# A change to a kernel

A Trainium2 kernel in raw Bass. Each change is traced through the code before it is run; then its result is given, and at the end why.

## The inputs

From the reference program:

~~~python
D_MODEL = 1024
BATCH = 1
SEQ = 256
DEPTH = 2
D_MLSTM = D_MODEL
N_MLSTM_HEADS = 4
MLSTM_HEAD_DIM = D_MLSTM // N_MLSTM_HEADS
D_CONV = D_MODEL
N_CONV_GROUPS = 8
D_MIX = D_MLSTM + D_CONV
D_IN_PROJ = 2 * D_MLSTM + 2 * D_CONV
MLSTM_CONV_K = 4
CONFORMER_CONV_K = 31
CHUNK = 128
D_FF = 4 * D_MODEL
N_ADA = 6
EPS = 1e-6
DEPTH_2 = 1
MEM_LEN = 256
RMS_EPS = 1e-6
NEG_INF = -1e30
FORCE = 1e6
POOL_WINDOWS = (2, 4, 8, 16)
POOL_GROUPS = len(POOL_WINDOWS)
POOL_GROUP_DIM = D_MODEL // 8
POOL_WIDTH = POOL_GROUPS * POOL_GROUP_DIM
NSA_HEADS = 16
NSA_KV_HEADS = 4
NSA_GROUP = NSA_HEADS // NSA_KV_HEADS
HEAD_DIM = 64
NSA_WIDTH = NSA_HEADS * HEAD_DIM
KV_WIDTH = NSA_KV_HEADS * HEAD_DIM
CMP_LEN = 32
CMP_STRIDE = 16
SEL_BLOCK = 64
N_SELECT = 16
WINDOW = 512
NSA_Q_BLOCK = 64
X_HEADS = 4
X_HEAD_DIM = 128
X_WIDTH = X_HEADS * X_HEAD_DIM
N_BUCKETS = 32
MAX_DISTANCE = 128
PEER_HEADS = 8
N_KEYS = 128
N_EXPERTS = N_KEYS * N_KEYS
PEER_QDIM = 256
PEER_HALF = PEER_QDIM // 2
def setup_inputs(seed=0):
    out = dict(first_inputs(seed))
    for name, value in second_inputs(seed + 1).items():
        if name != "x":
            out[name + "_2"] = value
    return out
def setup_inputs(seed=0):
    import zlib
    import numpy as np
    out = dict(_drawn_inputs(seed))
    spreads = {}
    factors = {'b_conv_m': 5.224,
     'g_mh': 3.716,
     'b_dw': 3.966,
     'g_cn': 2.967,
     'b_cn': 8.0,
     'pe_k_2': 64.0,
     'g_mem_2': 8.0,
     'g_ffn_2': 5.874,
     'rel_bias_2': 3.061,
     'pool_scale_2': 3.895}
    for name, (base, spread) in spreads.items():
        noise = np.random.default_rng([zlib.crc32(name.encode()), seed]).standard_normal(out[name].shape)
        drawn = base * np.exp(spread * noise) if base else spread * noise
        out[name] = __import__('jax').numpy.asarray(drawn.astype(out[name].dtype))
    for name, factor in factors.items():
        out[name] = (out[name] * factor).astype(out[name].dtype)
    return out
~~~

## The kernel

This version passes the check below. Parts that the changes do not touch are left out, as marked.

~~~python
from contextlib import ExitStack
import concourse.bass as bass
import numpy as np
from concourse import mybir
ALU = mybir.AluOpType
ACT = mybir.ActivationFunctionType
AX = mybir.AxisListType
F32 = mybir.dt.float32
U32 = mybir.dt.uint32
P = 128
T = 256
D = 1024
CT = D // P
# ... lines 14 to 16 left out
FF = 4 * D
# ... lines 18 to 21 left out
SLOT = 2048
# ... lines 23 to 30 left out
B_CONV_M, G_MH, B_DW, G_CN, B_CN = 80, 88, 96, 104, 112
# ... lines 32 to 36 left out
NCMP = (T - CMP_LEN) // CMP_STRIDE + 1
# ... lines 38 to 40 left out
PH, TOPK = 8, 16
# ... lines 42 to 45 left out
SLOTS = 2 * PH * TOPK
SINGLES = SLOTS - 8
GROUPS = [(m, BATCH) for m in range(0, SINGLES, BATCH)] + [(m, 1) for m in range(SINGLES, SLOTS)]
WEIGHED = {n: [] for n in range(SLOTS)}
# ... lines 50 to 52 left out
QUERY_AT = {h: 2 * TOPK * (h - AHEAD) + (8 if h > AHEAD else 20) if h >= AHEAD else 0 for h in range(1, PH)}
SCORES_AT = {h: QUERY_AT[h] + (10 if h >= AHEAD else 6) for h in range(1, PH)}
RETRIEVED = {u: [TOPK * (u - AHEAD) + k for k in (3, 7, 11)] for u in range(4, 2 * PH)} | {1: [4, 5, 6], 2: [13, 15, 17], 3: [22, 26, 30]}
# ... lines 56 to 83 left out
def job_columns(a, name, l, j):
# ... lines 85 to 90 left out
    if name in ("q0", "q1", "q2", "q3"):
        starts = [512 + 256 * int(name[1]) + HD * (r + 2 * hf) for r in range(2) for hf in range(2)]
# ... lines 93 to 112 left out
def lay_out(a):
# ... lines 114 to 117 left out
    ada = np.concatenate([a["w_ada"][l].T for l in range(DEPTH)]).reshape(DEPTH * ADA_TILES, P, D)
    out["ada_first"] = ada[:ADA_FIRST].reshape(2, PAIRS, P, D).transpose(1, 2, 0, 3)
    out["ada_rest"] = ada[ADA_FIRST:].reshape(-1, 2, P, D).transpose(0, 2, 1, 3)
# ... lines 121 to 132 left out
        for lo in (0, HD):
# ... lines 134 to 160 left out
def build_program(nc, a, out):
    ctx = ExitStack()
    with ctx:
# ... lines 164 to 181 left out
        ada_in = cut(2048 * ADA_BUFS).rearrange("p (b m d) -> p b m d", b=ADA_BUFS, d=D)
# ... lines 183 to 211 left out
        h_tok = piece(8192, 2048).rearrange("p (s d) -> p s d", s=2)
# ... lines 213 to 216 left out
        uv = [piece(lo, 2 * D) for lo in (4096, 6144, 14336, 16384, 18432, 22528, 12288, 20480, 24576, 10240, 26624)]
# ... lines 218 to 222 left out
        row_square = tmp[:, 2:4, :].rearrange("p c t -> p (c t)")
        aside = sb("aside", [P, SLOT + D])
        memT = aside[:, 0:SLOT].rearrange("p (c t) -> p c t", t=T)
        kxT = aside[:, SLOT:SLOT + D].rearrange("p (c t) -> p c t", t=T)
        g_fin = aside[:, SLOT:SLOT + D]
# ... lines 228 to 232 left out
        def small_piece(lo, n, rows=P):
# ... lines 234 to 260 left out
        ada_first = region[:, 0:16384].rearrange("p (j m d) -> p j m d", j=PAIRS, d=D)
# ... lines 262 to 284 left out
        mstat = sb("mstat", [P, 2, 2])
        warm = sb("warm", [P, 1])
        top_v = small_piece(0, 64).rearrange("p (c k) -> p c k", k=TOPK)
        top_i = small_piece(64, 64).bitcast(U32).rearrange("p (c k) -> p c k", k=TOPK)
        top_f = small_piece(128, 64).rearrange("p (c k) -> p c k", k=TOPK)
        best = small_piece(192, 32).rearrange("p (c k) -> p c k", k=TOPK)
        pos = small_piece(224, 32).bitcast(U32).rearrange("p (c k) -> p c k", k=TOPK)
# ... lines 292 to 296 left out
        gate = small_piece(704, 256).rearrange("p (u k) -> p u k", k=TOPK)
        gsum = sb("gsum", [P, 2 * PH])
        v_mean = gsum[:, 8:16]
        dots = small_piece(960, 256).rearrange("p (u k) -> p u k", k=TOPK)
        wgt = small_piece(1216, 256).rearrange("p (u k) -> p u k", k=TOPK)
        query_late = [aside[:, 0:SLOT], first[:, 0:SLOT], small_piece(1536, SLOT)]
        iota16 = sb("iota16", [P, TOPK])
        bias_dram = nc.dram_tensor("bias_dram", (P, NH, 512), F32, kind="Internal").ap()
        pj = [ctx.enter_context(nc.psum_tensor(f"pj{i}", [P, 2, T], F32)) for i in range(2)]
        st = ctx.enter_context(nc.psum_tensor("st", [P, CT, T], F32))
        ms = [ctx.enter_context(nc.psum_tensor(f"ms{i}", [P, 2, T], F32)) for i in range(2)]
        sems = {}
        def sem(name):
            if name not in sems:
                sems[name] = ctx.enter_context(nc.semaphore(name))
            return sems[name]
# ... lines 313 to 330 left out
                elif name[:7] == "nsa_out":
                    MERGE_BANKS.append(banks % 2)
                    banks += 1
                else:
                    banks += 2 if name == "mix" else 1
                if k == 0:
                    banks += 1 if g == "x" else 2 * (s + 1)
            banks += 1
        MERGE_BANKS += [(banks + k) % 2 for k in range(4)]
        block = ctx.enter_context(nc.Block())
        @block.sync
        def _(sp):
            sp.dma_start(c_act, a["c"].partition_broadcast(P)).then_inc(sem("c_in"), 16)
            n = 0
            for what in EARLY:
                if what == "x":
                    sp.dma_start(xT[:, :, :], a["x_cols"]).then_inc(sem("x_in"), 16)
                elif what == "cols":
                    sp.dma_start(pc[:, :, :], a["cols"]).then_inc(sem("params_in"), 16)
                elif what == "ring":
                    sp.dma_start(ring[:, n, :], a["ring_w"][n]).then_inc(ring_full[n], 16)
                    n += 1
                else:
                    j = int(what[3:])
                    sp.dma_start(ada_first[:, j], a["ada_first"][j]).then_inc(sem(f"ada_first{j}"), 16)
            sp.wait_ge(sem("ada_used"), ADA_FIRST - 2)
            sp.dma_start(memtok, a["mem_2"][0].rearrange("(s p) d -> p s d", p=P)).then_inc(sem("mem_in"), 16)
            sp.dma_start(pc2[:, :], a["cols2"]).then_inc(sem("params2_in"), 16)
            sp.dma_start(pe_T[:, :, :], a["pe_cols"]).then_inc(sem("params2_in"), 16)
            def load_layer(l):
                if l:
                    sp.wait_ge(sem("head_done"), H * l)
                sp.dma_start(wqkv[:, :, :, :], a["wqkv"][l]).then_inc(sem("wqkv_in"), 16)
                sp.dma_start(wg[:, :, :], a["wg"][l]).then_inc(sem("wg_in"), 16)
                sp.wait_ge(sem("x_spread"), 2 * l + 1)
                sp.dma_start(wvT, a["wvT"][l].rearrange("p (c d) -> p c d", d=DH)).then_inc(sem("wg_in"), 16)
                sp.dma_start(bg[0:2 * H, :], a["b_gates"][l].rearrange("(g o) -> g o", o=1)).then_inc(sem("wg_in"), 16)
            for n, (name, l, j) in enumerate(jobs):
                if n >= RING:
                    sp.wait_ge(sem("slot_used"), n - RING + 1)
                    sp.dma_start(ring[:, n % RING, :], a["ring_w"][n]).then_inc(ring_full[n % RING], 16)
                if name == "w_in" and j == 3:
                    load_layer(l)
                elif name == "gm0":
                    sp.dma_start(query_late[0], a["query_late"][0]).then_inc(sem("late_in"), 16)
                elif name == "gm2":
                    sp.wait_ge(sem("x_ready"), 2 * DEPTH * CT)
                    sp.dma_start(query_late[1], a["query_late"][1]).then_inc(sem("late_in"), 16)
                elif name == "x_out1":
                    sp.wait_ge(sem("scores_kept"), 2 * G)
                    sp.wait_ge(sem("mix_kept"), 1)
                    sp.dma_start(query_late[2], a["query_late"][2]).then_inc(sem("late_in"), 16)
            sp.wait_ge(sem("scores_kept"), len(UNITS))
# ... lines 384 to 390 stand in the diff
        def _(pool):
            nc.gpsimd.memset(ident[:, :], 0.0).then_inc(sem("pool_c"), 1)
            nc.gpsimd.memset(causal[:, :, :], 0.0).then_inc(sem("pool_c"), 1)
            nc.gpsimd.memset(pick[:, :, :], 0.0).then_inc(sem("pool_c"), 1)
            nc.gpsimd.memset(to_row[:, :, :], 0.0)
            nc.gpsimd.memset(bg[:, :], 0.0)
            nc.gpsimd.memset(ones[:, :], 1.0)
            nc.gpsimd.memset(vwide[:, :], 0.0)
            nc.gpsimd.memset(eps_col[:, :], EPS)
            nc.gpsimd.memset(tiny_col[:, :], 1e-36)
            nc.gpsimd.memset(rows_at[:, :], 0.0)
            nc.gpsimd.memset(zrow[:, :], 0.0).then_inc(sem("pool_c"), 1)
            pool.wait_ge(sem("pool_c"), 4)
            nc.gpsimd.affine_select(out=ident[:, :], in_=ident[:, :], compare_op=ALU.not_equal, fill=1.0, base=0,
                                    pattern=[[-1, P]], channel_multiplier=1)
            nc.gpsimd.affine_select(out=causal[:, :, :], in_=causal[:, :, :], compare_op=ALU.is_ge, fill=NEG, base=0,
                                    pattern=[[-P, 2], [1, T]], channel_multiplier=-1)
            nc.gpsimd.affine_select(out=to_row[:, 0:CT - 1, :], in_=to_row[:, 0:CT - 1, :], compare_op=ALU.not_equal, fill=1.0, base=0,
                                    pattern=[[1, CT - 1], [-1, CT]], channel_multiplier=0)
            nc.gpsimd.affine_select(out=rows_at.rearrange("p (q c) -> p q c", q=2), in_=rows_at.rearrange("p (q c) -> p q c", q=2),
                                    compare_op=ALU.not_equal, fill=1.0, base=0, pattern=[[-1, 2], [-2, 32]], channel_multiplier=1)
            for n, at in enumerate((0, 40, 80, 120)):
                pool.wait_ge(sem("pool_c"), 4 + n)
                nc.gpsimd.affine_select(out=fold[:, :], in_=fold[:, :], compare_op=ALU.not_equal, fill=1.0, base=-at,
                                        pattern=[[-1, 2 * H]], channel_multiplier=1).then_inc(sem("pool_c"), 1)
            for n in range(4):
                i = nc.gpsimd.affine_select(out=pick[:, :, :], in_=pick[:, :, :], compare_op=ALU.not_equal, fill=1.0, base=-32 * n,
                                            pattern=[[-1, H], [0, P]], channel_multiplier=1)
                if n < 3:
                    i.then_inc(sem("pool_c"), 1)
                    pool.wait_ge(sem("pool_c"), 9 + n)
            i.then_inc(sem("consts"), 1)
            nc.gpsimd.memset(has[:, :], 1.0).then_inc(sem("pool_c"), 1)
            pool.wait_ge(sem("pool_c"), 12)
            nc.gpsimd.affine_select(out=has[:, :], in_=has[:, :], compare_op=ALU.is_ge, fill=0.0, base=-(CMP_LEN - 1),
                                    pattern=[[0, 1]], channel_multiplier=1)
            nc.gpsimd.iota(iota16[:, :], pattern=[[1, TOPK]], base=0, channel_multiplier=0,
                           allow_small_or_imprecise_dtypes=True).then_inc(sem("pool_c"), 1)
            pool.wait_ge(sem(f"ada_first{PAIRS - 1}"), 16)
            for n in range((DEPTH * ADA_TILES - ADA_FIRST) // 2):
                if n >= ADA_BUFS:
                    pool.wait_ge(sem("ada_used"), ADA_FIRST + 2 * (n - ADA_BUFS + 1))
                pool.dma_start(ada_in[:, n % ADA_BUFS], a["ada_rest"][n]).then_inc(sem(f"ada_full{n % ADA_BUFS}"), 16)
            pool.wait_ge(sem("head_done"), H * DEPTH)
            pool.dma_start(onehot[0:N_BUCKETS, :], a["onehot"]).then_inc(sem("bias_in"), 16)
            pool.dma_start(rel[0:N_BUCKETS, :], a["rel_bias_2"]).then_inc(sem("bias_in"), 16)
            pool.wait_ge(sem("mix_ready"), DEPTH * CT)
            pool.dma_start(wgn[:, :, :], a["wgn"]).then_inc(sem("wgn_in"), 16)
            pool.dma_start(wcmp[0], a["wcmp"][0]).then_inc(sem("wcmp_in"), 16)
            pool.wait_ge(sem("bias_rows"), 2)
            pool.dma_start(bias_dram.rearrange("p h u -> h p u"), bias_w[0:NH, :].unsqueeze(1).broadcast_to([NH, P, 512])).then_inc(sem("bias_out"), 16)
            pool.wait_ge(sem("bias_out"), 16)
            for s in range(2):
                n = P * (s + 1)
# ... lines 445 to 460 left out
            for n in range(2 * PH * TOPK):
                if n == 0 or n == 8:
                    pool.wait_ge(sem("ids_ready"), n // 8 + 1)
                elif n % TOPK == 0:
                    pool.wait_ge(sem("ids_ready"), n // TOPK + 2)
# ... lines 466 to 471 left out
                if n >= NBUF:
                    pool.wait_ge(sem("v_used"), n - NBUF + 1)
                if n >= SLOTS - 2:
# ... lines 475 to 480 left out
            for hf in range(2):
                for n in range(SLOTS - 2, SLOTS):
                    pool.wait_ge(sem("v_used"), n - NBUF + (3 if hf else 1))
                    i = 2 * hf + n % 2
                    nc.gpsimd.indirect_dma_start(
                        out=uv[n % NBUF][:, D * hf:D * hf + D], out_offset=None, in_=halves,
                        in_offset=bass.IndirectOffsetOnAxis(ap=half_ids[:, i:i + 1], axis=0)).then_inc(sem(f"uv_row{n % NBUF + 2 * hf}"), 16)
        @block.tensor
        def _(pe):
# ... lines 490 to 840 left out
            for m in range(2):
# ... lines 842 to 846 left out
                if m == 0:
                    pe.wait_ge(sem("cmp_kept"), 1)
                    for n in range(2):
                        lo, hi = 32 * n, 32 * n + 2 * NCMP
                        t = nc.tensor.transpose(ms[1 - n][:, 0, lo:hi], cmp_rows[lo:hi, :], ident[lo:hi, lo:hi])
# ... lines 852 to 884 left out
            acc = st.rearrange("p c t -> p (c t)").rearrange("p (s d) -> p s d", s=2)
            def turn_residual(s):
                pe.wait_ge(sem("scores_kept"), 8 + 2 * (1 - s))
                for c in range(CT):
                    i = nc.tensor.matmul(acc[:, s, P * c:P * c + P], xT[:, c, P * s:P * s + P], ident[:, :], start=(c % 4 == 0), stop=False)
# ... lines 890 to 906 left out
            def values(u):
# ... lines 908 to 919 left out
                halves = [b[HD * hf:HD * hf + HD, 0, :].rearrange("p (a t) -> p a t", a=2) for hf in range(2)]
                for m in range(2):
                    for j in range(s + 1):
                        for hf, o in enumerate(halves):
                            nc.tensor.matmul(o, v2[:, m, j, HD * g:HD * g + HD], probsT[:, m, j, hf:R:2, :], start=(m == 0 and j == 0), stop=False)
                for hf, o in enumerate(halves):
                    i = nc.tensor.matmul(o, vc[0:nb, gp, lo:lo + HD], pcmpT[0:nb, hf:R:2, :], start=False, stop=True)
# ... lines 927 to 962 left out
            def mix_out(s, count):
                nonlocal mixed_out
                for n in range(mixed_out, mixed_out + count):
# ... lines 966 to 968 left out
                    i = nc.tensor.matmul(acc[:, s, 256 * j:256 * j + 256], merged[:, k, P * s:P * s + P], w_o[j][:, k, :], start=False, stop=(j % 2 == 1 and k == CT - 1))
# ... lines 970 to 972 left out
            def open_sums(s):
                pe.wait_ge(sem("tok_ready"), 3 * s + 2)
                pe.wait_ge(sem("x_tok_kept"), s + 1)
                for hf in range(2):
                    i = nc.tensor.matmul(acc[:, s, 512 * hf:512 * hf + 512], ident[:, :], x_tok[:, s, 512 * hf:512 * hf + 512], start=True, stop=False)
                i.then_inc(sem("sums_open"), 1)
            def to_channels(s):
                for hf in range(2):
                    pe.wait_ge(sem("tok_ready"), 3 * s + hf + 1)
                    b = take_bank().rearrange("p a t -> p (a t)")
                    for c in range(4):
                        i = nc.tensor.transpose(b[:, P * c:P * c + P], h_tok[:, s, 512 * hf + P * c:512 * hf + P * c + P], ident[:, :])
                    i.then_inc(sem("tok_turned"), 1)
                    if s == 0 and hf == 0:
# ... lines 987 to 1035 left out
            for m in range(2 * PH * TOPK):
                u, k = divmod(m, TOPK)
# ... lines 1038 to 1043 left out
                if m >= SLOTS - 2:
                    pe.wait_ge(sem(f"uv_row{m % NBUF + 2}"), 16 * (m // NBUF + 1))
                for hf in range(2):
                    i = nc.tensor.matmul(acc[:, u % 2, 512 * hf:512 * hf + 512], diag[:, m % NDIAG, :], uv[m % NBUF][:, D + 512 * hf:D + 512 * hf + 512],
                                         start=False, stop=(u >= 2 * PH - 2 and k == TOPK - 1))
                    if m == SLOTS - 1 and hf == 0:
                        i.then_inc(sem("v_used"), 1)
                i.then_inc(sem("v_used"), 1)
        @block.scalar
        def _(act):
            steps = 0
            def link(i):
                nonlocal steps
                steps += 1
                i.then_inc(sem("act_step"), 1)
                act.wait_ge(sem("act_step"), steps)
# ... lines 1060 to 1063 left out
            def std_x():
# ... lines 1065 to 1067 left out
                nc.scalar.activation(x_inv, x_pos, ACT.Sqrt, bias=eps_col[:, 0:1], scale=1.0 / D).then_inc(sem("x_std"), 1)
            def norm_pair(n):
                act.wait_ge(sem("sums_kept"), n + 1)
                nc.scalar.activation(y_inv, y_sum, ACT.Sqrt, bias=eps_col[:, 0:1], scale=1.0 / D).then_inc(sem("y_std"), 1)
                act.wait_ge(sem("y_inv_ready"), n + 1)
                for s in range(2):
                    i = nc.scalar.activation(y_diag[:, P * s:P * s + P], ident[:, :], ACT.Copy, scale=y_inv[:, s:s + 1])
# ... lines 1075 to 1079 left out
            for c in range(CT):
                nc.scalar.activation(tmp[:, c, :], xT[:, c, :], ACT.Square).then_inc(sem("x_squared"), 1)
# ... lines 1082 to 1106 left out
            def drain_y(l, which, c, job, other=None):
# ... lines 1108 to 1111 left out
                nc.scalar.activation(y[:, c, :], src, ACT.Copy, scale=mod_scale[:, l, which, c:c + 1]).then_inc(sem("y_kept"), 1)
                if c > 1:
                    act.wait_ge(sem("y_summed"), CT * n + c)
                nc.scalar.activation(y_sq if c else y_acc, src, ACT.Square).then_inc(sem("proj_drained"), 1)
                bank += 1
                act.wait_ge(sem("y_kept"), CT * n + c + 1)
                nc.scalar.activation(yg_sq if c else yg_acc, y[:, c, :], ACT.Square).then_inc(sem("y_squared"), 1)
            def drain_u(l, js, other=None):
                for j in js:
                    drain(U[:, 2 * j:2 * j + 2, :], ACT.Sigmoid if j >= 12 or 4 <= j < 8 else ACT.Copy, job=("w_in", l, j), other=other)
# ... lines 1122 to 1126 left out
            for l in range(DEPTH):
# ... lines 1128 to 1133 left out
                else:
                    drain_u(l, W_IN_ORDER[:4])
                    act.wait_ge(sem("mem_in"), 16)
                    for t in range(2):
                        link(nc.scalar.activation(mem_square, memtok[:, t, :], ACT.Square, accum_out=mstat[:, 0, t:t + 1]))
                    nc.scalar.activation(mstat[:, 1, :], mstat[:, 0, :], ACT.Sqrt, bias=eps_col[:, 0:1], scale=1.0 / D).then_inc(sem("mem_std"), 1)
                    drain_u(l, W_IN_ORDER[4:8])
                    act.wait_ge(sem("mem_scaled"), 1)
                    for t in range(2):
                        i = nc.scalar.activation(memtok[:, t, :], memtok[:, t, :], ACT.Copy, scale=mstat[:, 1, t:t + 1])
# ... lines 1144 to 1147 left out
                    for m in range(CT):
                        i = nc.scalar.activation(memT[:, m, :], st[:, m, :], ACT.Copy, scale=pc2[:, G_MEM2 + m:G_MEM2 + m + 1])
                    i.then_inc(sem("memT_ready"), 1)
                for hp in range(2):
                    for s in range(2):
                        qkv += 1
                        act.wait_ge(sem("qkv_made"), qkv)
                        for h in (2 * hp, 2 * hp + 1):
                            i = nc.scalar.activation(vtok[:, s, DH * h:DH * h + DH], pj[bank % 2][:, h % 2, :], ACT.Identity, accum_out=v_mean[:, H * s + h:H * s + h + 1])
# ... lines 1157 to 1160 left out
                link(nc.scalar.activation(v_mean, v_mean, ACT.Copy, scale=-1.0 / DH))
# ... lines 1162 to 1164 left out
                for h in range(H):
# ... lines 1166 to 1171 left out
                    if h:
                        drain(qT[:, 2 * h - 2:2 * h, :], ACT.Copy)
                drain(qT[:, 6:8, :], ACT.Copy)
                for h in range(H):
                    drain(kT[:, 2 * h:2 * h + 2, :], ACT.Copy)
# ... lines 1177 to 1180 left out
                link(nc.scalar.activation(fgr[:, 0, :], ms[0][0:H, 1, :], ACT.Copy))
                link(nc.scalar.activation(fgr[:, 1, :], fgr[:, 0, :], ACT.Abs))
                link(nc.scalar.activation(fgr[:, 1, :], fgr[:, 1, :], ACT.Exp, scale=-1.0))
# ... lines 1184 to 1192 left out
                nc.scalar.activation(en_rows, st[0:64, 5, :], ACT.Exp, scale=-1.0)
                for h in range(H):
# ... lines 1195 to 1199 left out
                    nc.scalar.activation(qT[:, 2 * h:2 * h + 2, :], st[:, 6:8, :], ACT.Square).then_inc(sem("hm_squared"), 1)
# ... lines 1201 to 1204 left out
                nc.scalar.activation(vrow, st[0:64, 2, :], ACT.Sqrt, bias=tiny_col[0:64, 0:1], scale=1.0 / DH).then_inc(sem("var_std"), 1)
                keep_mem("memv0" if l else "memk0", l, ms[1][:, 0, :]).then_inc(sem("mem_kept"), 1)
                for b in range(4):
                    act.wait_ge(sem("gn_centred"), 4 * l + b + 1)
                    nc.scalar.activation(tmp[:, 2 * b:2 * b + 2, :], U[:, 16 + 2 * b:18 + 2 * b, :], ACT.Square).then_inc(sem("gn_squared"), 1)
                act.wait_ge(sem("var_made"), 2 * l + 2)
                nc.scalar.activation(vwide[:, :], ms[0][:, 0, :], ACT.Sqrt, bias=eps_col[:, 0:1], scale=1.0 / P).then_inc(sem("var_std"), 1)
                for c in range(CT):
                    if c % 2 == 0:
                        act.wait_ge(sem("gn_scaled"), 4 * l + c // 2 + 1)
                    nc.scalar.activation(U[:, 16 + c, :], U[:, 16 + c, :], ACT.Silu, bias=pc[:, l, B_CN + c:B_CN + c + 1],
                                         scale=pc[:, l, G_CN + c:G_CN + c + 1]).then_inc(sem("mix_ready"), 1)
# ... lines 1217 to 1223 left out
                for j in range(16):
# ... lines 1225 to 1227 left out
                    nc.scalar.activation(link_dst, link_dst, ACT.Square).then_inc(sem("proj_drained"), 1)
# ... lines 1229 to 1236 left out
            def drain2(dst, name, func=ACT.Copy, shape=None):
# ... lines 1238 to 1247 left out
            def keep_keys(m, name):
                nonlocal bank
                act.wait_ge(sem("slot_used"), job_at[(name, 2, 0)] + 1)
                for hf in range(2):
                    lo = HD * hf
                    i = nc.scalar.copy(k2T[m][lo:lo + HD, hf:G:2, :], pj[bank_of()][lo:lo + HD, :, :])
# ... lines 1254 to 1260 left out
            act.sem_inc(sem("cmpT_kept"), 1)
# ... lines 1262 to 1274 left out
            for hf in range(2):
                lo = HD * hf
                nc.scalar.copy(cmpk[lo:lo + HD, hf:G:2, :], ms[1][lo:lo + HD, 0, 0:2 * NCMP].rearrange("p (g c) -> p g c", g=2))
# ... lines 1278 to 1286 left out
            def keep_fill(name):
# ... lines 1288 to 1291 left out
                elif name == "mix":
                    for m in range(2):
                        act.wait_ge(sem("mixed"), m + 1)
                        for k in range(2):
                            c = 2 * m + k
                            i = nc.scalar.activation(poolT[:, c, :], pj[bank_of()][:, k, :], ACT.Copy, scale=pc2[:, POOL_SC2 + c:POOL_SC2 + c + 1])
# ... lines 1298 to 1300 left out
                    act.sem_inc(sem("mix_kept"), 1)
# ... lines 1302 to 1305 left out
                else:
                    j = int(name[4:])
                    drain2(poolT[:, 2 * j:2 * j + 2, :], name)
                    if j == 1:
                        act.wait_ge(sem("proj_drained"), bank)
                        act.sem_inc(sem("pool_kept"), 1)
            def exponentials(u):
# ... lines 1313 to 1316 left out
                if g == "x":
                    for h in range(XH):
                        i = nc.scalar.activation(pb[:, 0, h, :], pb[:, 0, h, :], ACT.Exp, bias=sv[:, 0, 1, h:h + 1], accum_out=sv[:, 1, 1, h:h + 1])
                else:
                    nb = NCMP if s else NCMP // 2
                    for r in range(R):
                        nc.scalar.activation(pcmp[:, u % 2, r, 0:nb], pcmp[:, u % 2, r, 0:nb], ACT.Exp, bias=sv[:, 0, 0, r:r + 1], accum_out=sv[:, 1, 0, r:r + 1])
                        for m in range(2):
                            i = nc.scalar.activation(pb[:, m, r, 0:n], pb[:, m, r, 0:n], ACT.Exp, bias=sv[:, 0, 1 + m, r:r + 1], accum_out=sv[:, 1, 1 + m, r:r + 1])
                i.then_inc(sem("exp_done"), 1)
            exponentials(0)
            for u, (g, s) in enumerate(UNITS):
# ... lines 1329 to 1347 left out
                act.sem_inc(sem("turned_kept"), 1)
# ... lines 1349 to 1361 left out
                act.sem_inc(sem("o_kept"), 1)
            merged_banks += 4
            nc.scalar.activation(warm[:, :], eps_col[:, :], ACT.Sqrt)
            acc = st.rearrange("p c t -> p (c t)").rearrange("p (s d) -> p s d", s=2)
            def keep_query(j):
# ... lines 1367 to 1370 left out
                act.sem_inc(sem("proj_drained"), 1)
# ... lines 1372 to 1375 left out
            def gate_exp(u):
                act.wait_ge(sem("best_ready"), u + 1)
                if u < 2:
                    act.wait_ge(sem("tok_ready"), 3 * u + 3)
                nc.scalar.activation(gate[:, u, :], gate[:, u, :], ACT.Exp, scale=row_inv[:, u % 2:u % 2 + 1], accum_out=gsum[:, u:u + 1])
            def weigh(g):
                first, size = GROUPS[g]
                u, k = divmod(first, TOPK)
                act.wait_ge(sem("u_used"), first + size)
                nc.scalar.activation(wgt[:, u, k:k + size], dots[:, u, k:k + size], ACT.Gelu, scale=row_inv[:, u % 2:u % 2 + 1]).then_inc(sem("gelu_done"), 1)
            def diagonals(g):
                first, size = GROUPS[g]
                act.wait_ge(sem("wgt_ready"), g + 1)
                for m in range(first, first + size):
                    u, k = divmod(m, TOPK)
                    if m >= NDIAG:
                        act.wait_ge(sem("v_used"), m - NDIAG + 1)
                    nc.scalar.activation(diag[:, m % NDIAG, :], ident[:, :], ACT.Copy, scale=wgt[:, u, k:k + 1]).then_inc(sem("diag_ready"), 1)
            for s in range(2):
                act.wait_ge(sem("acc_made"), s + 1)
                link(nc.scalar.activation(row_square, acc[:, s, 512:D], ACT.Square, accum_out=mstat[:, 1, s:s + 1]))
                act.sem_inc(sem("row_std"), 1)
                for hf in range(2):
                    act.wait_ge(sem("tok_turned"), 2 * s + hf + 1)
                    nc.scalar.copy(hT[:, 4 * hf:4 * hf + 4, P * s:P * s + P], pj[bank_of()][:, :, :].rearrange("p a t -> p (a t)").rearrange("p (c t) -> p c t", t=P)).then_inc(sem("hp_ready"), 1)
                    act.wait_ge(sem("hp_ready"), 2 * s + hf + 1)
                    act.sem_inc(sem("proj_drained"), 1)
                    bank += 1
                act.wait_ge(sem("tok_ready"), 3 * s + 2)
                link(nc.scalar.activation(row_square, acc[:, s, 0:512], ACT.Square, accum_out=mstat[:, 0, s:s + 1]))
                link(nc.scalar.activation(mstat[:, 1, s:s + 1], mstat[:, 1, s:s + 1], ACT.Identity, bias=eps_col[:, 0:1], scale=1.0 / D))
                nc.scalar.activation(mstat[:, 1, s:s + 1], mstat[:, 0, s:s + 1], ACT.Sqrt, bias=mstat[:, 1, s:s + 1], scale=1.0 / D).then_inc(sem("row_std"), 1)
                if s:
                    gate_exp(0)
                act.wait_ge(sem("x_turned"), 2)
                nc.scalar.copy(x_tok[:, s, :], acc[:, s, :]).then_inc(sem("x_tok_kept"), 1)
                if s:
                    weigh(0)
                act.wait_ge(sem("query0_made"), s + 1)
                nc.scalar.copy(qpT[:, 0:2, P * s:P * s + P], pj[bank_of()][:, :, 0:P]).then_inc(sem("qp_kept"), 1)
                act.wait_ge(sem("qp_kept"), s + 1)
                act.sem_inc(sem("proj_drained"), 1)
                bank += 1
            act.wait_ge(sem("sub_scores"), 2)
            nc.scalar.copy(s_sb[:, 0, 2:4, :], ms[0][:, 1, :].rearrange("p (q t) -> p q t", q=2)).then_inc(sem("sub_scores_kept"), 1)
            def final_std(s):
                act.wait_ge(sem("v_used"), (2 * PH - 1 + s) * TOPK)
                link(nc.scalar.activation(h_tok[:, s, :], acc[:, s, :], ACT.Square, accum_out=mstat[:, 0, s:s + 1]))
                nc.scalar.activation(mstat[:, 1, s:s + 1], mstat[:, 0, s:s + 1], ACT.Sqrt, bias=eps_col[:, 0:1], scale=1.0 / D).then_inc(sem("row_std"), 1)
            for u in range(2 * PH):
                if u:
                    gate_exp(u)
                for g, (first, size) in enumerate(GROUPS):
                    if first // TOPK != u:
                        continue
                    if g:
                        weigh(g)
                    diagonals(g)
                    for head in range(1, PH):
                        if first + size == QUERY_AT[head] + 6:
                            keep_query(head)
                        elif first + size == (SCORES_AT[head] + 2) // 2 * 2:
                            keep_scores(head)
                    if u == 2 * PH - 1 and (first + size) % TOPK == 6:
                        final_std(0)
# ... lines 1441 to 1451 stand in the diff
            invs = 0
            def count(i):
                nonlocal steps
                steps += 1
                i.then_inc(sem("dve_step"), 1)
                return steps
            def link(i):
                dve.wait_ge(sem("dve_step"), count(i))
            def link_to(i, name, value):
                i.then_inc(sem(name), 1)
                dve.wait_ge(sem(name), value)
            def keep_x_sum():
                nonlocal invs
                invs += 1
                link_to(nc.vector.tensor_scalar(x_pos, x_sum, 0.0, None, ALU.max), "x_sum_kept", invs)
            def invert_x():
                dve.wait_ge(sem("x_std"), invs)
                link(nc.vector.reciprocal(x_inv, x_inv))
                for s in range(2):
                    i = nc.vector.tensor_scalar(x_diag[:, P * s:P * s + P], ident[:, :], x_inv[:, s:s + 1], None, ALU.mult)
                i.then_inc(sem("x_diag_ready"), 1)
            def over_channels(t):
                return t.unsqueeze(1).broadcast_to([P, CT, T])
            def col(l, at, c):
                return pc[:, l, at + c:at + c + 1]
            def pre_norm(l, which, c):
                if c == 0:
                    dve.wait_ge(sem("x_spread"), 2 * l + which + 1)
                nc.vector.scalar_tensor_tensor(hT[:, c, :], xT[:, c, :], mod_scale[:, l, which, c:c + 1], ms[1][:, 0, :],
                                               ALU.mult, ALU.mult).then_inc(sem("h_scaled"), 1)
            def gain_norm_mix(c):
                if c == 0:
                    dve.wait_ge(sem("x_spread"), 2 * DEPTH + 1)
                nc.vector.scalar_tensor_tensor(hT[:, c, :], xT[:, c, :], pc2[:, G_MIX2 + c:G_MIX2 + c + 1], ms[1][:, 0, :],
                                               ALU.mult, ALU.mult).then_inc(sem("h_ready"), 1)
            def sum_pair(n, between=None):
                for c in range(CT):
                    dve.wait_ge(sem("y_kept"), CT * n + c + 1)
                    if c:
                        dve.wait_ge(sem("y_summed"), CT * n + c)
                    i = nc.vector.tensor_tensor(xy if c else xy_acc, xT[:, c, :], y[:, c, :], ALU.mult)
                    if 0 < c < CT - 1:
                        made = count(i)
                        dve.wait_ge(sem("y_squared"), CT * n + c + 1)
                        nc.vector.tensor_tensor(y_acc, y_acc, y_sq, ALU.add)
                        nc.vector.tensor_tensor(yg_acc, yg_acc, yg_sq, ALU.add)
                        dve.wait_ge(sem("dve_step"), made)
                        i = nc.vector.tensor_tensor(xy_acc, xy_acc, xy, ALU.add)
                    i.then_inc(sem("y_summed"), 1)
                    if between:
                        between(c)
            def norm_pair(n, then):
                dve.wait_ge(sem("sums_made"), n + 1)
                link(nc.vector.tensor_copy(sums[:, 2:8], ms[0][:, 0, 0:6]))
                link_to(nc.vector.tensor_tensor(sums[:, 2:8], sums[:, 2:8], ms[0][:, 0, 6:12], ALU.add), "sums_kept", n + 1)
                dve.wait_ge(sem("y_std"), n + 1)
                link_to(nc.vector.reciprocal(y_inv, y_inv), "y_inv_ready", n + 1)
# ... lines 1509 to 1574 left out
            def invert_mem():
                dve.wait_ge(sem("mem_std"), 1)
                nc.vector.reciprocal(mstat[:, 1, :], mstat[:, 1, :]).then_inc(sem("mem_scaled"), 1)
            def modulation(l, first, last_col, kinds):
# ... lines 1579 to 1584 left out
                dve.sem_inc(sem("mod_kept"), 1)
# ... lines 1586 to 1603 left out
            dve.sem_inc(sem("mod_kept"), 1)
            dve.wait_ge(sem("pool_c"), 13)
            for l in range(DEPTH):
# ... lines 1607 to 1646 left out
                nc.vector.reciprocal(vrow, vrow).then_inc(sem("var_inverse"), 1)
# ... lines 1648 to 1666 left out
                nc.vector.reciprocal(vwide[:, :], vwide[:, :]).then_inc(sem("var_inverse"), 1)
# ... lines 1668 to 1688 left out
            for m in range(2):
                for g in range(2):
                    for hf in range(2):
                        src = cmpT[:, m, g, 16 * hf:16 * hf + 16 * NCMP].rearrange("p (c i) -> p c i", i=16)
                        i = nc.vector.tensor_tensor(blk[:, m, g, :, 16 * hf:16 * hf + 16], src,
                                                    pe_T[:, m, 16 * hf:16 * hf + 16].unsqueeze(1).broadcast_to([P, NCMP, 16]), ALU.add)
            i.then_inc(sem("blk_ready"), 1)
            def both_halves(k):
                for hf in range(2):
                    lo, other = HD * hf, HD * (1 - hf)
                    i = nc.vector.tensor_copy(k[other:other + HD, hf:G:2, :], k[lo:lo + HD, hf:G:2, :])
# ... lines 1700 to 1722 left out
            def scaled_scores(u):
# ... lines 1724 to 1729 left out
                if g == "x":
                    link(nc.vector.tensor_scalar(pb[:, 0], st[:, 0:R, :], float(P) ** -0.5, None, ALU.mult))
                    dve.sem_inc(sem("scores_kept"), 1)
# ... lines 1733 to 1742 left out
                dve.sem_inc(sem("scores_kept"), 1)
# ... lines 1744 to 1748 left out
            def probabilities(u):
# ... lines 1750 to 1753 left out
                if g == "x":
                    link(nc.vector.reciprocal(sv[:, 2, 1, :], sv[:, 1, 1, :]))
# ... lines 1756 to 1758 left out
                link(nc.vector.reciprocal(sv[:, 2], sv[:, 1]))
# ... lines 1760 to 1804 left out
            acc = st.rearrange("p c t -> p (c t)").rearrange("p (s d) -> p s d", s=2)
            dve.wait_ge(sem("g_ffn_in"), 16)
            def norm_tokens(s):
                dve.wait_ge(sem("acc_made"), s + 1)
                for hf in range(2):
                    if hf:
                        dve.wait_ge(sem("row_std"), 2 * s + 1)
                    lo = 512 * hf
                    nc.vector.tensor_tensor(h_tok[:, s, lo:lo + 512], acc[:, s, lo:lo + 512], g_ffn[:, lo:lo + 512], ALU.mult).then_inc(sem("tok_ready"), 1)
            def invert_row(s):
                dve.wait_ge(sem("row_std"), 2 * s + 2)
                nc.vector.reciprocal(row_inv[:, s:s + 1], mstat[:, 1, s:s + 1]).then_inc(sem("tok_ready"), 1)
# ... lines 1817 to 1827 left out
            def ids_of(u, at, n, wide=TOPK):
                h, t = divmod(u, 2)
                tf = top_f[:, 2 * t:2 * t + 2, 0:wide]
                lo, hi = TOPK * t + at, TOPK * t + at + n
                nc.vector.tensor_single_scalar(half[:, 0, lo:hi], pos[:, t, at:at + n], 4 if wide == TOPK else 3, ALU.logical_shift_right)
                link(nc.vector.tensor_single_scalar(half[:, 1, lo:hi], pos[:, t, at:at + n], wide - 1, ALU.bitwise_and))
                link(nc.vector.tensor_copy(half_f[:, :, lo:hi], half[:, :, lo:hi]))
                e = eq[:, 512 * t:512 * t + 2 * wide * n].rearrange("p (q k j) -> p q k j", q=2, j=wide)
                for q in range(2):
                    i = nc.vector.tensor_tensor(e[:, q], half_f[:, q, lo:hi].unsqueeze(2).broadcast_to([P, n, wide]),
                                                iota16[:, 0:wide].unsqueeze(1).broadcast_to([P, n, wide]), ALU.is_equal)
                link(i)
                link(nc.vector.tensor_tensor(e, e, tf.unsqueeze(2).broadcast_to([P, 2, n, wide]), ALU.mult))
                link(nc.vector.tensor_reduce(part[:, :, lo:hi], e, AX.X, ALU.add))
                nc.vector.scalar_tensor_tensor(ids[:, TOPK * u + at:TOPK * u + at + n], part[:, 0, lo:hi], float(P), part[:, 1, lo:hi],
                                               ALU.mult, ALU.add).then_inc(sem("ids_ready"), 1)
            def retrieve_ids(u):
                h, t = divmod(u, 2)
                nc.vector.tensor_copy(top_f[:, 2 * t:2 * t + 2], top_i[:, 2 * t:2 * t + 2])
                ids_of(u, 0, TOPK)
                if u == 2 * PH - 1:
                    dve.wait_ge(sem("ids_ready"), 2 * PH + 1)
                    link(nc.vector.tensor_scalar(half_ids[:, 0:2], ids[:, SLOTS - 2:SLOTS], 2.0, None, ALU.mult))
                    nc.vector.tensor_scalar(half_ids[:, 2:4], half_ids[:, 0:2], 1.0, None, ALU.add).then_inc(sem("ids_ready"), 1)
            def pair_sums(u):
                t = u % 2
                tv = top_v[:, 2 * t:2 * t + 2]
                link(nc.vector.tensor_tensor(cand[:, t, :].rearrange("p (i j) -> p i j", i=TOPK), tv[:, 0, :].unsqueeze(2).broadcast_to([P, TOPK, TOPK]),
                                             tv[:, 1, :].unsqueeze(1).broadcast_to([P, TOPK, TOPK]), ALU.add))
            def gate_of(u):
                t = u % 2
                link(nc.vector.tensor_scalar(gate[:, u, :], best[:, t, :], best[:, t, 0:1], None, ALU.subtract))
                dve.sem_inc(sem("best_ready"), 1)
            norm_tokens(0)
            dve.wait_ge(sem("sub_scores"), 1)
            scores0 = ms[0][:, 0, :].rearrange("p (q t) -> p q t", q=2)
            for c in range(2):
                i = nc.vector.max(top_v[:, c, 0:8], scores0[:, c, :])
            link(i)
            for c in range(2):
                nc.vector.max_index(top_i[:, c, 0:8], top_v[:, c, 0:8], scores0[:, c, :])
            grid = cand[:, 0, 0:64]
            link(nc.vector.tensor_tensor(grid.rearrange("p (i j) -> p i j", i=8), top_v[:, 0, 0:8].unsqueeze(2).broadcast_to([P, 8, 8]),
                                         top_v[:, 1, 0:8].unsqueeze(1).broadcast_to([P, 8, 8]), ALU.add))
            nc.vector.tensor_copy(top_f[:, 0:2, 0:8], top_i[:, 0:2, 0:8])
            link(nc.vector.max(best[:, 0, 0:8], grid))
            link(nc.vector.max_index(pos[:, 0, 0:8], best[:, 0, 0:8], grid))
            ids_of(0, 0, 8, 8)
            for c in range(2):
                i = nc.vector.match_replace(s_sb[:, 0, c, :], top_v[:, c, 0:8], scores0[:, c, :], -3.0e38)
            link_to(i, "sub_scores_kept", 1)
            for c in range(2):
                i = nc.vector.max(top_v[:, c, 8:16], s_sb[:, 0, c, :])
            link(i)
            for c in range(2):
                i = nc.vector.max_index(top_i[:, c, 8:16], top_v[:, c, 8:16], s_sb[:, 0, c, :])
            link(i)
            nc.vector.tensor_copy(top_f[:, 0:2, 8:16], top_i[:, 0:2, 8:16])
            pair_sums(0)
            link(nc.vector.match_replace(cand[:, 0, :], best[:, 0, 0:8], cand[:, 0, :], -3.0e38))
            link(nc.vector.max(best[:, 0, 8:16], cand[:, 0, :]))
            link(nc.vector.max_index(pos[:, 0, 8:16], best[:, 0, 8:16], cand[:, 0, :]))
            gate_of(0)
# ... lines 1891 to 1901 stand in the diff
                for coming in range(1, 2 * PH):
                    tops, pairs, numbers = RETRIEVED[coming]
                    if n == tops:
                        retrieve_tops(coming)
                    elif n == pairs:
                        retrieve_pairs(coming)
                    elif n == numbers:
                        retrieve_ids(coming)
                u, k = divmod(n, TOPK)
                dve.wait_ge(sem(f"uv_row{n % NBUF}"), 16 * (n // NBUF + 1))
                row = uv[n % NBUF][:, 0:D]
                nc.vector.tensor_tensor_reduce(row, row, h_tok[:, u % 2, :], 1.0, 0.0, ALU.mult, ALU.add, dots[:, u, k:k + 1]).then_inc(sem("u_used"), 1)
                for g, first, size in WEIGHED[n]:
                    u, k = divmod(first, TOPK)
                    dve.wait_ge(sem("gelu_done"), g + 1)
                    if k == 0:
# ... lines 1918 to 1927 stand in the diff
    from concourse.bass_utils import run_bass_kernel_spmd as _run
    nc = _bacc.Bacc("TRN2", target_bir_lowering=False, num_devices=1, dynamic_dma_scratch_size=4096)
    arrays, aps = {}, {}
    dist = _np.arange(256)
    large = 16 + (_np.log(_np.maximum(dist, 1) / 16.0) / _np.log(128 / 16.0) * 16).astype(_np.int64)
    bucket = _np.where(dist < 16, dist, _np.minimum(large, N_BUCKETS - 1))
    onehot = _np.zeros((N_BUCKETS, 512), _np.float32)
    onehot[bucket, 255 - dist] = 1.0
    t = _np.arange(T)
    rcount = _np.stack([1.0 / _np.minimum(t + 1, w) for w in POOL_WINDOWS]).astype(_np.float32)
    laid = lay_out({name: _np.asarray(v) for name, v in inputs.items()})
    for name, v in list(laid.items()) + [("onehot", onehot), ("rcount", rcount)]:
        v = _np.ascontiguousarray(v)
        arrays[f"in_{name}"] = v
        aps[name] = nc.dram_tensor(f"in_{name}", v.shape, mybir.dt.from_np(v.dtype), kind="ExternalInput").ap()
    out = nc.dram_tensor("out_0", (1, T, D), F32, kind="ExternalOutput").ap()
    build_program(nc, aps, out)
    r = _run(nc, [arrays], core_ids=[0])
    return r.results[0]["out_0"]
~~~

## The check

Each version is built for the chip and then run in the instruction-level simulator with its race detector on. The run must end, and the outputs must be finite and agree with the reference within bounds. A version can fail by a data race, a semaphore race, a deadlock, NaN or inf, wrong values, a read of memory that it has not written, or a refusal by the build. The simulator fills memory that was never written with NaN and refuses most reads of bytes that still belong to an earlier tile.

## Change 1, to the kernel above

~~~diff
--- before.py
+++ after.py
@@ -384,7 +384,10 @@
             sp.dma_start(g_fin, a["g_final_2"].partition_broadcast(P)).then_inc(sem("late_in"), 16)
             sp.wait_ge(sem("u_used"), SLOTS)
             for n, (s, lo, hi) in enumerate(((0, 0, D), (1, 0, 512), (1, 512, D))):
-                sp.wait_ge(sem("out_ready"), n + 1)
+                if n < 2:
+                    sp.wait_ge(sem("out_ready"), n + 1)
+                else:
+                    sp.wait_ge(sem("last_ready"), 1)
                 sp.dma_start(out[0, P * s:P * s + P, lo:hi], h_tok[:, s, lo:hi]).then_inc(sem("out_done"), 16)
             sp.wait_ge(sem("out_done"), 48)
         @block.gpsimd
@@ -1441,11 +1444,13 @@
             nc.scalar.activation(gsum[:, 0:1], eps_col[:, :], ACT.Sqrt)
             act.wait_ge(sem("out_ready"), 1)
             act.wait_ge(sem("v_used"), SLOTS)
-            link(nc.scalar.activation(h_tok[:, 1, 0:512], acc[:, 1, 0:512], ACT.Square, accum_out=mstat[:, 0, 0:1]))
+            link(nc.scalar.activation(row_square, acc[:, 1, 0:512], ACT.Square, accum_out=mstat[:, 0, 0:1]))
             link(nc.scalar.activation(mstat[:, 1, 0:1], mstat[:, 0, 0:1], ACT.Identity, bias=eps_col[:, 0:1], scale=1.0 / D))
             act.wait_ge(sem("v_used"), SLOTS + 1)
-            link(nc.scalar.activation(h_tok[:, 1, 512:D], acc[:, 1, 512:D], ACT.Square, accum_out=mstat[:, 0, 1:2]))
+            link(nc.scalar.activation(row_square, acc[:, 1, 512:D], ACT.Square, accum_out=mstat[:, 0, 1:2]))
             nc.scalar.activation(mstat[:, 1, 1:2], mstat[:, 0, 1:2], ACT.Sqrt, bias=mstat[:, 1, 0:1], scale=1.0 / D).then_inc(sem("row_std"), 1)
+            act.wait_ge(sem("tok_ready"), 7)
+            nc.scalar.activation(h_tok[:, 1, 512:D], h_tok[:, 1, 512:D], ACT.Copy, scale=mstat[:, 1, 1:2]).then_inc(sem("last_ready"), 1)
         @block.vector
         def _(dve):
             steps = 0
@@ -1891,11 +1896,19 @@
             ids_of(0, 8, 8)
             invert_row(0)
             norm_tokens(1)
-            def final_norm(s):
-                dve.wait_ge(sem("row_std"), s + 5)
-                link(nc.vector.reciprocal(mstat[:, 1, s:s + 1], mstat[:, 1, s:s + 1]))
-                for lo, hi in ((0, D),) if s == 0 else ((0, 512), (512, D)):
-                    nc.vector.scalar_tensor_tensor(h_tok[:, s, lo:hi], acc[:, s, lo:hi], mstat[:, 1, s:s + 1], g_fin[:, lo:hi], ALU.mult, ALU.mult).then_inc(sem("out_ready"), 1)
+            def final_norm_early():
+                dve.wait_ge(sem("row_std"), 5)
+                link(nc.vector.reciprocal(mstat[:, 1, 0:1], mstat[:, 1, 0:1]))
+                nc.vector.scalar_tensor_tensor(h_tok[:, 0, :], acc[:, 0, :], mstat[:, 1, 0:1], g_fin, ALU.mult, ALU.mult).then_inc(sem("out_ready"), 1)
+            def final_norm_late():
+                for hf in range(2):
+                    lo = 512 * hf
+                    dve.wait_ge(sem("v_used"), SLOTS + hf)
+                    i = nc.vector.tensor_tensor(h_tok[:, 1, lo:lo + 512], acc[:, 1, lo:lo + 512], g_fin[:, lo:lo + 512], ALU.mult)
+                link(i)
+                dve.wait_ge(sem("row_std"), 6)
+                link_to(nc.vector.reciprocal(mstat[:, 1, 1:2], mstat[:, 1, 1:2]), "tok_ready", 7)
+                nc.vector.tensor_scalar(h_tok[:, 1, 0:512], h_tok[:, 1, 0:512], mstat[:, 1, 1:2], None, ALU.mult).then_inc(sem("out_ready"), 1)
             for n in range(SLOTS):
                 if n == 1:
                     invert_row(1)
@@ -1918,10 +1931,10 @@
                         link(nc.vector.reciprocal(gsum[:, u:u + 1], gsum[:, u:u + 1]))
                     nc.vector.scalar_tensor_tensor(wgt[:, u, k:k + size], wgt[:, u, k:k + size], gsum[:, u:u + 1], gate[:, u, k:k + size],
                                                    ALU.mult, ALU.mult).then_inc(sem("wgt_ready"), 1)
-                if n == SLOTS - TOPK + 11:
+                if n == SLOTS - TOPK + 8:
                     dve.wait_ge(sem("late_in"), 64)
-                    final_norm(0)
-            final_norm(1)
+                    final_norm_early()
+            final_norm_late()
 def kernel(**inputs):
     import numpy as _np
     import concourse.bacc as _bacc
~~~

### Trace

1. The diff, hunk by hunk.
   - Sync: the third store (`s=1`, columns 512 to 1023) waits on a new semaphore `last_ready` at 1, where it waited on `out_ready` at 3.
   - ScalarE tail: two Square outputs move from `h_tok[:, 1, ...]` to `row_square` (`tmp[:, 2:4, :]`). A wait `tok_ready` 7 and an in-place Copy of `h_tok[:, 1, 512:D]` scaled by `mstat[:, 1, 1:2]` are added.
   - VectorE definitions: `final_norm(s)` becomes `final_norm_early` (row half 0) and `final_norm_late`. The late one multiplies `acc[:, 1]` by `g_fin` on `v_used` before `row_std` 6, then inverts, then scales columns 0 to 511.
   - VectorE loop: the early norm moves from `n == SLOTS - 5` to `n == SLOTS - 8`.

2. Stores. `out_ready` now gets one increment from `final_norm_early` and one from the last `tensor_scalar`, total 2. The sync waits are 1 and 2, then `last_ready` 1 from the ScalarE Copy. `out_done` still reaches 48. Each store waits for the final writer of its columns: 0 to 511 of half 1 from VectorE, 512 to 1023 from ScalarE. This closes.

3. Is `tok_ready` 7 reachable and unique? Each `norm_tokens` adds 2 and each `invert_row` adds 1, so two halves make 6. The seventh comes from `link_to(nc.vector.reciprocal(mstat[:, 1, 1:2], ...), "tok_ready", 7)`. Printed waits elsewhere ask for at most 6 (`3 * u + 3` with u = 1). The seventh is issued after `row_std` 6, which ScalarE raises at its tail. So no earlier wait can be met by it.

4. `row_std`: two per s makes 4, `final_std(0)` makes 5, the tail Sqrt makes 6. The waits for 5 and 6 match. There is no cycle: VectorE's `v_used` waits depend on PE, whose last `diag` needs `wgt_ready` from VectorE's finished loop. The Sqrt does not wait on VectorE's late multiply, and the ScalarE Copy waits on the reciprocal, which waits on the Sqrt.

5. `v_used` values at the end, with SLOTS = 256. Trips m = 0 to 254 give 255. At m = 255, hf = 0 raises it to 256 after the matmul into `acc[:, 1, 0:512]`, and hf = 1 raises it to 257. VectorE waits 256 for the first half and 257 for the second. The data in PSUM is therefore final before each read.

6. Does the early norm wait on work that VectorE has not yet produced? At n = 248 it waits for `row_std` 5, raised by `final_std(0)` after the ScalarE group that ends at 246 within u = 15. That needs `v_used` 240 and `wgt_ready` for groups ending at or before 246. VectorE issues those through `WEIGHED[n]`, whose filling is left out. With the wait now at 248, a weighing lag above the room left would hang; the lag is not printed. The `u_used` waits up to 246 are satisfied. This stays open without being a finding.

7. `mstat`: ScalarE overwrites `mstat[:, 1, 0:1]` only after `out_ready` 1, which follows VectorE's last use of it. `mstat[:, 1, 1:2]` is written by the Sqrt, inverted by VectorE after `row_std` 6, and read by the ScalarE Copy after `tok_ready` 7. Each hand-over has its semaphore.

8. `row_square` and `h_tok`. The two tail Squares write one buffer, separated by `link`. Its earlier ScalarE writes were linked too. Other uses of `tmp` lie in left-out lines. In `h_tok[:, 1]`, VectorE's second multiply is covered by `link(i)`, then the reciprocal raises `tok_ready` 7, so the ScalarE Copy reads completed columns. VectorE's `tensor_scalar` touches only 0 to 511 and the Copy only 512 to 1023. One old reason for waiting, ScalarE scribbling squares into `h_tok`, is gone.

9. PSUM banks. `st` is `[P, 8, 256]` fp32, 8192 bytes per partition, four banks. `acc[:, 1, 0:512]` fills `st`'s third bank and `acc[:, 1, 512:D]` its fourth. Who reads the third at the tail? ScalarE: `act.wait_ge(sem("v_used"), SLOTS)` then `activation(row_square, acc[:, 1, 0:512], ACT.Square, ...)`. VectorE: `dve.wait_ge(sem("v_used"), SLOTS + hf)` with hf = 0, then `tensor_tensor(h_tok[:, 1, lo:lo + 512], acc[:, 1, lo:lo + 512], ...)`. Both are released by the same increment to 256. ScalarE's other gate, `out_ready` 1, is raised back at n = 248.

10. Does anything order the two reads? VectorE raises nothing between its loop and the reciprocal. ScalarE raises `act_step`, which VectorE does not wait on, and `row_std` 6, which VectorE waits on only after both multiplies. In the old text VectorE's read of `acc[:, 1]` followed `row_std` 6, after both Squares. That order has been removed.

11. Is read against read harmless? The Trainium skill's PSUM page says that any two different engines on one bank and quadrant at once raise `PSUM_COLLISION`, ScalarE read with VectorE read included, and that the readers mostly get wrong data. Both operands here cover 128 partitions, so every quadrant is shared. The kernel's own earlier norm agrees: in `norm_tokens`, the VectorE read of the second half waits `row_std` at `2 * s + 1`, after ScalarE's Square of that half, and ScalarE's Square of the first half waits `tok_ready` at `3 * s + 2`. Those gates keep two read streams off one bank; the new tail has no counterpart.

12. The fourth bank has the same shape. VectorE reads `acc[:, 1, 512:D]` on `v_used` 257, and ScalarE squares it on 257 after its two links. Nothing orders the pair either, though their overlap depends on timing.

13. Legality. The added VectorE `tensor_tensor` takes one PSUM input and one SBUF input. The added `tensor_scalar` and ScalarE Copy use SBUF operands with `[P, 1]` scales. `g_fin` arrival is covered by `late_in` 64 at n = 248. The growth is one semaphore.

14. Weighing. The bank conflict of steps 9 to 11 is released by one shared increment, so overlap is expected on every normal schedule. The early-norm lag of step 6 is only possible. The forecast is a report of unordered same-bank PSUM access between ScalarE and VectorE at the tail.

Verdict before the run: it fails with a data race (chance of passing: 10 in 100).

### Result

The version failed with a data race.

~~~text
PsumBankConflict: PSUM bank conflict (core 0): Activation READ(st) and the earlier DVE READ(st) both use PSUM bank 4, partitions 0-31, and nothing orders them: the earlier instruction is DVE instruction #2395 and engine Activation is only synchronized with DVE instructions through #2394.
Prior Instruction I-12655 : DVE TensorTensor wait:S[v_used]>=256 out=[dt.float32@region_set+9216:[[32768, 128], [1, 512]]] in=[dt.float32@st_set+1024:[[2048, 128], [1, 512]], dt.float32@aside_set+2048:[[3072, 128], [1, 512]]] op=AluOpType.mult 
Current Instruction I-8820 : ACT Activation wait:S[v_used]>=256 out=[dt.float32@tmp_set+512:[[2048, 128], [1, 512]], dt.float32@mstat_set:[[4, 128], [1, 1]]] in=[dt.float32@st_set+1024:[[2048, 128], [1, 512]], 0, 1, 0] func=ActivationFunctionType.Square  update:S[act_step]++1
~~~

## Trying a fix

Steps 9 to 11 found this. PSUM bank 4 is the bank at `st_set+1024`, `acc[:, 1, 0:512]`. Activation I-8820 and DVE I-12655, instruction #2395, both wait only for `v_used` 256. Each half, step 12's included, needs a hand-over; opposite half orders keep the early multiply.

~~~diff
--- before.py
+++ after.py
@@ -1446,9 +1446,11 @@
             act.wait_ge(sem("v_used"), SLOTS)
             link(nc.scalar.activation(row_square, acc[:, 1, 0:512], ACT.Square, accum_out=mstat[:, 0, 0:1]))
+            act.sem_inc(sem("row_std"), 1)
             link(nc.scalar.activation(mstat[:, 1, 0:1], mstat[:, 0, 0:1], ACT.Identity, bias=eps_col[:, 0:1], scale=1.0 / D))
             act.wait_ge(sem("v_used"), SLOTS + 1)
+            act.wait_ge(sem("tok_ready"), 7)
             link(nc.scalar.activation(row_square, acc[:, 1, 512:D], ACT.Square, accum_out=mstat[:, 0, 1:2]))
             nc.scalar.activation(mstat[:, 1, 1:2], mstat[:, 0, 1:2], ACT.Sqrt, bias=mstat[:, 1, 0:1], scale=1.0 / D).then_inc(sem("row_std"), 1)
-            act.wait_ge(sem("tok_ready"), 7)
+            act.wait_ge(sem("tok_ready"), 8)
             nc.scalar.activation(h_tok[:, 1, 512:D], h_tok[:, 1, 512:D], ACT.Copy, scale=mstat[:, 1, 1:2]).then_inc(sem("last_ready"), 1)
         @block.vector
@@ -1902,11 +1904,10 @@
                 nc.vector.scalar_tensor_tensor(h_tok[:, 0, :], acc[:, 0, :], mstat[:, 1, 0:1], g_fin, ALU.mult, ALU.mult).then_inc(sem("out_ready"), 1)
             def final_norm_late():
-                for hf in range(2):
-                    lo = 512 * hf
-                    dve.wait_ge(sem("v_used"), SLOTS + hf)
-                    i = nc.vector.tensor_tensor(h_tok[:, 1, lo:lo + 512], acc[:, 1, lo:lo + 512], g_fin[:, lo:lo + 512], ALU.mult)
-                link(i)
+                dve.wait_ge(sem("v_used"), SLOTS + 1)
+                link_to(nc.vector.tensor_tensor(h_tok[:, 1, 512:D], acc[:, 1, 512:D], g_fin[:, 512:D], ALU.mult), "tok_ready", 7)
                 dve.wait_ge(sem("row_std"), 6)
-                link_to(nc.vector.reciprocal(mstat[:, 1, 1:2], mstat[:, 1, 1:2]), "tok_ready", 7)
+                link(nc.vector.tensor_tensor(h_tok[:, 1, 0:512], acc[:, 1, 0:512], g_fin[:, 0:512], ALU.mult))
+                dve.wait_ge(sem("row_std"), 7)
+                link_to(nc.vector.reciprocal(mstat[:, 1, 1:2], mstat[:, 1, 1:2]), "tok_ready", 8)
                 nc.vector.tensor_scalar(h_tok[:, 1, 0:512], h_tok[:, 1, 0:512], mstat[:, 1, 1:2], None, ALU.mult).then_inc(sem("out_ready"), 1)
             for n in range(SLOTS):
~~~

`row_std` 6 now puts VectorE's first-half read after ScalarE's linked Square, and `tok_ready` 7 puts ScalarE's second-half Square after VectorE's multiply. Each engine signals before it waits, so no cycle arises. The Sqrt gives `row_std` 7 and the reciprocal `tok_ready` 8; both new counts have matching waits. Reaching I-12655 suggests that the earlier norm at n = 248 does not hang. The main remaining risk is an unprinted user of `tmp`. Chance of passing: 90 in 100.

The patched version passed the check.

The pass confirms that both halves are now ordered. It was not run on a chip. The patch cures the fault: VectorE takes columns 512 to 1023 first, still before the final `row_std`. It gives up the start of VectorE's first multiply at `v_used` 256. The second half's hand-over was not tested alone.

## Why change 1 failed

The rule that decides the case is on the PSUM page of the Trainium skill: ScalarE and VectorE reads that overlap on one bank and quadrant raise `PSUM_COLLISION`, and colliding readers mostly get wrong data. The message shows the missing order. Before the change, VectorE read `acc[:, 1]` only after the final `row_std`, hence after both linked Squares.

The trace in hindsight. Steps 9 to 11 decided it: one increment releases both reads, nothing stands between them, and reads against reads collide.

One step is false, in a detail that does not change the verdict. Step 10 says that VectorE raises nothing between its loop and the reciprocal, but `link(i)` raises `dve_step` there, after both multiplies. No printed ScalarE line waits on `dve_step`, so the two reads stay unordered. The numbers of step 6 hold: (16 - 1 + 0) * 16 = 240, and 246 % 16 = 6.

Step 6 rested on the left-out filling of `WEIGHED`. The patched version leaves the early norm at `SLOTS - TOPK + 8` and passes, and the failing run had already reached the tail reads that come after it, so the doubt about a hang is settled. Step 8 left other users of `tmp` unseen; the patched version keeps `row_square` there and passes. Step 12's second pair is not named by the message; the patched version orders it by `tok_ready` 7, with VectorE's multiply first.

To carry over. When a VectorE read of a PSUM bank is moved ahead of a ScalarE handshake, check whether ScalarE also accesses that bank in the same quadrant with nothing left to order the two, whichever increments release them; two reads need an order as much as a read and a write.
